# A change to a kernel

A Trainium2 kernel in Tile. Each change is traced through the code before it is run; then its result is given, and at the end why.

## The inputs

From the reference program:

~~~python
D_MODEL = 1024
BATCH = 1
SEQ = 1024
DEPTH = 2
D_MIX = D_MODEL
A_HEADS = 4
A_HEAD_DIM = 64
A_WIDTH = A_HEADS * A_HEAD_DIM
CHUNK = 128
B_HEADS = 8
B_HEAD_DIM = 64
B_WIDTH = B_HEADS * B_HEAD_DIM
DILATED_PAIRS = ((128, 1), (512, 4), (2048, 16))
ROT_DIM = B_HEAD_DIM // 4
ROPE_THETA = 500000.0
C_WIDTH = D_MIX - A_WIDTH - B_WIDTH
SSM_GROUP = 16
SSM_GROUPS = C_WIDTH // SSM_GROUP
SSM_STATE = 64
DT_MIN = 0.001
DT_MAX = 0.1
PROJ_WIDTH = 2 * A_WIDTH + 3 * B_WIDTH + C_WIDTH
N_EXPERTS = 16
N_EXPERT_GROUPS = 4
EXPERTS_PER_GROUP = N_EXPERTS // N_EXPERT_GROUPS
TOP_K = 2
D_EXPERT = D_MODEL // 2
MOE_BLOCK = 128
ALPHA = (2.0 * DEPTH) ** 0.25
BETA = (8.0 * DEPTH) ** -0.25
LN_EPS = 1e-5
NEG_INF = -1e30
kernel_name = 'hybrid_gmlp_dilated_s5_moe_deepnorm'
~~~

The reference program's inputs, by name, type and shape:

~~~text
x: float32 [1, 1024, 1024]
c: float32 [1, 1024]
positions: int32 [1, 1024]
ada_w: float32 [2, 1024, 6144]
ada_b: float32 [2, 6144]
w_in: float32 [2, 1024, 2304]
gm_ln_g: float32 [2, 256]
gm_ln_b: float32 [2, 256]
gm_ws: float32 [2, 4, 128, 128]
gm_bs: float32 [2, 4, 128]
ssm_lam_re: float32 [2, 16, 64]
ssm_lam_im: float32 [2, 16, 64]
ssm_log_dt: float32 [2, 16]
ssm_b_re: float32 [2, 16, 64, 16]
ssm_b_im: float32 [2, 16, 64, 16]
ssm_c_re: float32 [2, 16, 16, 64]
ssm_c_im: float32 [2, 16, 16, 64]
ssm_d: float32 [2, 16, 16]
glu_w: float32 [2, 256, 256]
glu_b: float32 [2, 256]
w_out: float32 [2, 1024, 1024]
ln1_g: float32 [2, 1024]
ln1_b: float32 [2, 1024]
router_w: float32 [1024, 16]
router_bias: float32 [16]
exp_w_gate: float32 [2, 16, 1024, 512]
exp_w_up: float32 [2, 16, 1024, 512]
exp_w_down: float32 [2, 16, 512, 1024]
ln2_g: float32 [2, 1024]
ln2_b: float32 [2, 1024]
~~~

## The kernel

This version passes the check below. Parts that the changes do not touch are left out, as marked.

~~~python
import math
from contextlib import ExitStack
from types import SimpleNamespace
import concourse.bass as bass
import concourse.tile as tile
from concourse import mybir
F32 = mybir.dt.float32
F32R = mybir.dt.float32r
I32 = mybir.dt.int32
AF = mybir.ActivationFunctionType
OP = mybir.AluOpType
AX = mybir.AxisListType
# ... lines 13 to 15 left out
T, D, DEPTH = 1024, 1024, 2
NT = T // 128
GRP, CH, ST = 16, 16, 64
NE, FE = 16, 512
# ... lines 20 to 59 left out
    def __init__(self, at=None):
        self.at = at
def _aps(xs):
    return [x for x in xs if isinstance(x, bass.AP)]
# ... lines 64 to 72 left out
        f, fl, kind = getattr(self._e, name), self._fl, self._kind
# ... lines 74 to 77 left out
class Flow:
    def __init__(self):
        self.now, self.seq, self.idle = 0.0, 0, 0.0
        self.tasks, self.live, self.back, self.key = [], {}, {}, {}
        self.busy = {"act": 0.0, "dve": 0.0, "pool": 0.0, "sp": 0.0, "dma": 0.0}
        self.ready, self.last, self.loose, self.filled = {}, {}, set(), {}
        self.most, self.has, self.of = {}, {}, {}
    def _start(self, kind, ins, outs):
        t = 0.0
        for x in ins + outs:
# ... lines 88 to 91 left out
        for x in outs:
            n = x.tensor.name
            if n not in self.loose and x.space != DRAM:
                t = max(t, self.last.get(n, 0.0))
        return t
    def _done(self, kind, ins, outs, end):
        for x in ins + outs:
            n = x.tensor.name
            self.last[n] = max(self.last.get(n, 0.0), end)
# ... lines 101 to 116 left out
    def note(self, kind, op, a, k):
# ... lines 118 to 123 left out
        ins = [x for x in aps if not any(x is o for o in outs)]
        scalars = any(isinstance(k.get(s), bass.AP) for s in ("bias", "scale")) or (
            op == "tensor_scalar" and len(ins) > 1) or "accum_out" in k
        t = max(self.busy[kind], self._start(kind, ins, outs))
        t += self.cost(kind, op, aps, scalars)
        self.busy[kind] = t
        self._done(kind, ins, outs, t)
        return t
    def dma(self, q, out, in_, ins=()):
        n = out.tensor.name
        outs = [] if self.last.get(n, 0.0) and self.last[n] == self.ready.get(n, (0.0, ""))[0] == self.filled.get(n) else [out]
        t = max(self.busy[q], self._start(q, [in_, *ins], outs))
        self.busy[q] = t = t + {"sp": 0.06, "act": 0.06, "pool": 1.05}[q]
        size = min(x.shape[0] * _free(x) for x in (out, in_))
        self.busy["dma"] = t = max(self.busy["dma"], t + 0.6) + size * 4 / 345e3
        self._done("dma", [in_, *ins], [out], t + 1.6)
        self.filled[n] = self.last[out.tensor.name]
        return t + 1.8
    def pe(self, us, out, ins, first=True):
        t = max(self.now, self._start("pe", ins, [out] if first else []))
        self.idle += t - self.now
        self.now = t = t + us
        self._done("pe", ins, [out], t)
    def on(self, *xs):
        return ("until", max(self.ready[x.tensor.name][0] + 0.2 for x in xs))
    def spawn(self, gen, prio=0):
        t = {"g": gen, "p": prio, "n": self.seq, "at": 0.0, "need": None, "send": None, "done": Event()}
        self.seq += 1
        self.tasks.append(t)
        self.tasks.sort(key=lambda t: (t["p"], t["n"]))
        return t["done"]
    def free(self, *tiles):
        for t in tiles:
            n = t.tensor.name
            k = self.key.pop(n)
            g = self.of.pop(n, None)
            if g:
                self.has[g] -= 1
            self.live[k] -= 1
            self.back.setdefault(k, []).append(self.last.get(n, 0.0))
    def _slots(self, t):
        out = []
        for pl in t["need"][1]:
# ... lines 167 to 170 left out
            out += [(x, i, pl) for i, x in enumerate(sorted(b))]
# ... lines 172 to 183 left out
    def _grant(self, t):
        _, _, shape, dt, m = t["need"]
        got = []
        for at, i, pl in self._slots(t)[:m or 1]:
# ... lines 188 to 199 left out
            self.last[n] = at
            got.append(tl)
        t["send"] = got if m else got[0]
    def run(self, until):
        while any(e.at is None for e in until):
# ... lines 205 to 213 left out
            else:
                assert soon is not None, ["no task can go on"] + [
# ... lines 216 to 221 left out
    def _step(self, t):
# ... lines 223 to 236 left out
        elif r[0] != "go":
            t["need"] = r
RAWS, UNITS, CHUNK = 2, 6, 1024
class Unit:
    def __init__(self, src, pools, n=512, after=None):
        self.src, self.pools, self.n, self.after = src, pools, n, after
# ... lines 243 to 249 left out
class Trunk:
    def __init__(self, ctx, tc, I, out):
        self.tc, self.nc, self.I, self.out = tc, tc.nc, I, out
        fl = self.fl = Flow()
        self.free = fl.free
# ... lines 255 to 257 left out
        self.wp = ctx.enter_context(tc.tile_pool(name="w", bufs=1))
        self.ps = ctx.enter_context(tc.tile_pool(name="ps", bufs=1, space=PSUM))
        self.dp = ctx.enter_context(tc.tile_pool(name="dram", bufs=1, space=DRAM))
# ... lines 261 to 267 left out
    def tile(self, pool, shape, dt, tag, bufs, m=None):
        return ("tile", [(pool, tag, bufs)], shape, dt, m)
    def dma(self, out, in_, q="sp"):
        {"sp": self.nc.sync, "act": self.nc.scalar, "pool": self.nc.gpsimd}[q].dma_start(out, in_)
        return self.fl.dma(q, out, in_)
# ... lines 273 to 285 left out
        return self.dma(dst, bass.AP(tensor=row.tensor, offset=row.offset,
                                     ap=[[0, dst.shape[0]], [1, dst.shape[-1]]]), q)
    def pace(self, us, kind="dve"):
        while self.fl.busy[kind] > self.fl.now + us:
            yield ("until", self.fl.busy[kind] - us)
    def calm(self):
        return self.pace(self.slack)
# ... lines 293 to 295 left out
    def rstd(self, tp, var, n=1, steps=False):
        v = self.v
        mk = lambda s, dt=F32: tp.tile([128, n], dt, name="rs_" + s, tag=f"rs_{s}{n}", bufs=self.small if n == 1 else 3)
# ... lines 299 to 321 left out
    def stats(self, tp, xs, width, junk=None, steps=False, act=False):
        n, nb = len(xs), max(1, width // 512)
        mv = tp.tile([128, n, 2], F32, name="bn_m", tag=f"bn_m{n}", bufs=self.small if n == 1 else 3)
        for j, x in enumerate(xs):
            if junk is not None and (j or n == 1 or act):
                s = tp.tile([128, 2], F32, name="bn_a", tag="bn_a", bufs=self.small)
                self.a.activation(junk, x, AF.Copy, accum_out=s[:, 0:1])
                self.a.activation(s[:, 1:2], s[:, 0:1], AF.Copy, scale=-1.0 / (32 * D))
                self.a.activation(mv[:, j, 0:1], s[:, 0:1], AF.Copy, scale=1.0 / D)
                self.a.activation(junk, x, AF.Square, bias=s[:, 1:2], scale=1.0 / 32, accum_out=mv[:, j, 1:2])
                if steps:
                    yield ("until", self.fl.ready[mv.tensor.name][0])
                continue
            st = tp.tile([128, nb, 6], F32, name="bn_s", tag="bn_s", bufs=self.small)
            for k in range(nb):
                self.v.bn_stats(st[:, k], x[:, k * (width // nb):(k + 1) * (width // nb)])
            self.v.bn_aggr(mv[:, j], st.rearrange("p a b -> p (a b)"))
            if steps:
                yield ("until", self.fl.busy["dve"])
        rs = yield from self.rstd(tp, mv[:, :, 1], n, steps)
        return [(mv[:, j, 0:1], rs[:, j:j + 1]) for j in range(n)]
    def affine(self, dst, x, st, scale, shift, tmp):
        self.v.scalar_tensor_tensor(tmp, x, st[0], scale, op0=OP.subtract, op1=OP.mult)
        self.v.scalar_tensor_tensor(dst, tmp, st[1], shift, op0=OP.mult, op1=OP.add)
    def affine_by(self, dst, x, st, scale, shift, tp):
        nm = tp.tile([128, 1], F32, name="nm", tag="nm", bufs=self.small)
# ... lines 348 to 365 left out
    def tr4(self, pb, xs, perm=None):
        for k, x in enumerate(xs):
# ... lines 368 to 371 left out
    def consts(self):
# ... lines 373 to 376 left out
        self.small = 4
# ... lines 378 to 389 left out
        self.rope = self.loose(cp.tile([128, 2, NT, 8], F32, name="rope"))
# ... lines 391 to 417 left out
        self.dma(R, bass.AP(tensor=self.dist.tensor, offset=self.dist.offset, ap=[[1, 128], [1, T]]), "act")
# ... lines 419 to 507 left out
    def param_loads(self, tp):
        I = self.I
        R = tp.tile([32, 2, 64], F32, name="R")
        for l in range(DEPTH):
            for w, n in enumerate(("ssm_lam_re", "ssm_lam_im")):
# ... lines 513 to 517 left out
        pos = tp.tile([128, NT], I32, name="pos")
        self.dma(pos, I["positions"].rearrange("o (t p) -> p (o t)", p=128), "act")
        return R, L0, pos
    def ssm_params(self, tp, R, L0, pos):
# ... lines 522 to 545 left out
        posf = tp.tile([128, NT], F32, name="posf")
# ... lines 547 to 603 left out
    def ssm_loads(self, l, tp):
        I = self.I
        tl = lambda s, sh: tp.tile(sh, F32, name="s_" + s, tag="s_" + s, bufs=1)
        B, Cn, Ds = tl("B", [128, 2, 8, 16]), tl("Cn", [128, 2, 2, 64]), tl("Ds", [16, 16, 16])
        for c, (bn, cn) in enumerate((("ssm_b_re", "ssm_c_re"), ("ssm_b_im", "ssm_c_im"))):
# ... lines 609 to 614 left out
    def ssm_setup(self, l, tp, B, Cn, Ds):
        v = self.v
        tl = lambda s, sh: tp.tile(sh, F32, name="s_" + s, tag="s_" + s, bufs=1)
# ... lines 618 to 634 left out
    def ssm_quarter(self, l, q, tp, Bb, C, Ds):
        v, S = self.g if l == 0 and q % 2 else self.v, self.ssm[l][q]
        tl = lambda s, sh: self.tile(tp, sh, F32, "s_" + s, 2 - l if s in ("W", "t9") else 1)
        g2 = slice(q * 2, q * 2 + 2)
        G = slice(l * 8 + q * 2, l * 8 + q * 2 + 2)
# ... lines 640 to 656 left out
        at = [self.dma(S[:, 3].rearrange("p (c k n) -> p c k n", c=2, k=2),
                       CA[:, :, :, 1:9].rearrange("p a b c d -> p a b (c d)"))]
# ... lines 659 to 689 left out
        sh = [128, 2, 8, 16]
        ub = [self.turn[1][:, c, :, G].rearrange("p k g -> p g k")[:, :, :, None].to_broadcast(sh) for c in range(2)]
        lb = [self.turn[0][:, c, :, G].rearrange("p k g -> p g k")[:, :, None, :].to_broadcast(sh) for c in range(2)]
        yield from self.cmul(two(Ev), ub, lb, t9[:, :, :8], v)
# ... lines 694 to 699 left out
    def ada_first(self):
        I, n = self.I, 1024
        wsrc = I["ada_w"][0].rearrange("(p k) n -> k p n", k=8)
        ws, at = [], {}
        for k in range(8):
            ws.append(self.loose((yield ("tile", self.slots, [128, 2, n], F32, None))))
# ... lines 706 to 718 left out
        def spread(h, c):
            t, ev = self.bc["sc" if h else "sh"]
# ... lines 721 to 734 left out
        for h, cs in parts:
            pb = yield self.bank("AY", len(cs))
            for k in range(8):
# ... lines 738 to 745 left out
                yield ("go",)
# ... lines 747 to 758 left out
    def ada(self, chunks, before, late=3.0, pe=True):
        yield ("wait", before)
        I, cp = self.I, self.cp
# ... lines 762 to 825 left out
    def row(self, tp, src, tag):
        t, ev = tp.tile([128, D], F32, name=tag, tag=tag, bufs=1), Event()
        def g():
            ev.at = self.bcast_load(t, src)
            yield ("go",)
# ... lines 831 to 834 left out
            yield ("wait", before[0])
        for u in units:
            if u.after:
                yield ("wait", u.after)
            if isinstance(u, Whole):
                u.tile = yield ("tile", u.pools, [128, 2 * CHUNK], F32, None)
                self.dma(u.tile.rearrange("p (k n) -> p k n", n=u.n), u.src())
                u.ready.at = self.fl.on(u.tile)[1]
                continue
            u.raw = yield ("tile", self.raws + u.more, [128, CHUNK], F32, None)
            if u.after:
                u.tile = yield ("tile", u.pools, [128, 2, CHUNK], F32R, None)
            self.dma(u.raw.rearrange("p (k n) -> p k n", n=u.n), u.src())
            u.loaded.at = self.fl.on(u.raw)[1]
    def splitter(self, units, before):
        if before:
            yield ("wait", before[1])
        for u in units:
            if isinstance(u, Whole):
                continue
            yield ("wait", u.loaded)
            if u.hold:
                yield ("wait", u.hold)
            if u.scale:
                g, last = u.scale
                yield ("wait", g.ready)
                r = u.raw.rearrange("p (k n) -> p k n", n=u.n)
                self.v.tensor_mul(r, r, g.tile[:, None, :].to_broadcast([128, CHUNK // u.n, u.n]))
                if last:
                    self.free(g.tile)
            if u.tile is None:
                u.tile = yield ("tile", u.pools, [128, 2, CHUNK], F32R, None)
            u.ready.at = self.split(u.tile[:, 0], u.tile[:, 1], u.raw)
            self.free(u.raw)
            yield ("go",)
    def weights(self, units):
        b = self.queue[-1] if self.queue else None
        self.queue.append((self.fl.spawn(self.loader(units, b), 0), self.fl.spawn(self.splitter(units, b), 1)))
    def transpose_in(self, i, h, last=None):
        t = self.hT[i] = yield ("tile", self.slots, [128, 2, 8, 128], F32R, None)
        for q in range(2):
            if last:
                yield from last(q)
            pb = yield self.bank()
            self.tr4(pb, [h[:, (q * 4 + k) * 128:(q * 4 + k + 1) * 128] for k in range(4)])
            o = slice(q * 4, q * 4 + 4)
            self.split(t[:, 0, o], t[:, 1, o], pb.rearrange("p (k n) -> p k n", k=4))
            self.free(pb)
            yield ("go",)
        self.hT_ready[i].at = self.fl.on(t)[1]
    def enter(self, l, tiles, tp, bc):
        n = len(tiles)
        xs = yield self.tile(tp, [128, D], F32, "x", 4, n)
        for i, x in zip(tiles, xs):
            self.dma(x, self.I["x"][0, i * 128:i * 128 + 128])
        yield self.fl.on(*xs)
        hs, junk = xs, tp.tile([128, D], F32, name="junk", tag="junk", bufs=1)
        st = yield from self.stats(tp, xs, D, junk if n > 1 else None)
        if n == 1:
            x, (mean, rs) = xs[0], st[0]
            yield ("wait", bc["sc"][1])
            self.v.scalar_tensor_tensor(x, x, mean, bc["sc"][0], op0=OP.subtract, op1=OP.mult)
            def shift(q):
                w = slice(q * 512, q * 512 + 512)
                yield ("wait", self.half[0][q])
                self.v.scalar_tensor_tensor(x[:, w], x[:, w], rs, bc["sh"][0][:, w], op0=OP.mult, op1=OP.add)
                if q == 1 and not tiles[0]:
                    self.shifted.at = self.fl.now
                yield self.fl.on(x)
            yield from self.transpose_in(tiles[0], x, shift)
            self.free(x)
            return
        for k in ("sc", "sh"):
            yield ("wait", bc[k][1])
        for k, x in enumerate(xs):
            if n > 1:
                yield from self.pace(1.0)
            self.affine(hs[k], x, st[k], bc["sc"][0], bc["sh"][0], hs[k])
            yield ("go",)
        for k, i in enumerate(tiles):
# ... lines 915 to 951 stand in the diff
        return [Unit(lambda u=u: src[u][:, :, c0:c0 + n], [(self.wp, "wu", UNITS)], n) for u in range(8 // kc)]
    def project(self, sets, last=False):
        for i in range(NT):
            yield ("wait", self.hT_ready[i])
            x = self.hT[i]
            for units, n, after in sets:
                kc = CHUNK // n
                pb = yield self.bank("A")
                for j, u in enumerate(units):
                    yield ("wait", u.ready)
                    for k in range(kc):
                        kk = j * kc + k
                        self.mm3(pb[:, :n], x[:, 0, kk], x[:, 1, kk], u.part(0, k), u.part(1, k), kk == 0, kk == 7)
                    if i == NT - 1:
                        self.free(u.tile)
                    if j % 2:
                        yield ("go",)
                after(i, pb)
            if last:
                self.free(x)
    def gmlp_setup(self, l, tp):
        I, v = self.I, self.v
        g = self.gm = {}
        mk = lambda s, sh: tp.tile(sh, F32, name="gm_" + s, tag="gm_" + s)
        wt, bs, lg, lb = (mk(*a) for a in (("wt", [128, 4, 128]), ("bs", [128, 4]), ("lg", [128, 256]), ("lb", [128, 256])))
        ws = yield self.tile(tp, [128, 512], F32, "uv", 2)
        w4 = ws.rearrange("p (h s) -> p h s", h=4)
        self.dma(w4, I["gm_ws"][l].rearrange("h t s -> t h s"))
        self.dma(bs, I["gm_bs"][l].rearrange("h t -> t h"))
        self.bcast_load(lg, I["gm_ln_g"][l])
        self.bcast_load(lb, I["gm_ln_b"][l])
        yield self.fl.on(ws)
        pb = yield self.bank()
        self.tr4(pb, [w4[:, h] for h in range(4)])
        v.tensor_mul(wt, pb.rearrange("p (a b) -> p a b", a=4), self.upper[:, None, :].to_broadcast([128, 4, 128]))
        self.free(pb, ws)
        g.update(wt=wt, bs=bs, lg=lg, lb=lb)
        self.pa_open.at = self.fl.now
    def gmlp(self, l, i, pb):
        yield ("wait", self.pa_open)
        v, g, tp = self.v, self.gm, self.pa
        uv = yield self.tile(tp, [128, 512], F32, "uv", 2)
        self.a.activation(uv, pb, AF.Gelu_apprx_tanh)
        self.free(pb)
        vv = uv[:, 256:512]
        t = yield self.tile(tp, [128, 256], F32, "gt", 2)
        yield self.fl.on(uv)
        st = yield from self.stats(tp, [vv], 256)
        self.affine(vv, vv, st[0], g["lg"], g["lb"], t)
        yield self.fl.on(uv)
        p2 = yield self.bank()
        for h in range(4):
            self.mm(p2[:, h * 64:h * 64 + 64], g["wt"][:, h], vv[:, h * 64:h * 64 + 64], True, True, 0.12)
        v.tensor_add(t.rearrange("p (h e) -> p h e", h=4), p2[:, 0:256].rearrange("p (h e) -> p h e", h=4),
                     g["bs"][:, :, None].to_broadcast([128, 4, 64]))
        v.tensor_mul(t, t, uv[:, 0:256])
        self.free(p2, uv)
        yield self.fl.on(t)
        p3 = yield self.bank()
        for k in range(2):
            self.tr(p3[:, k * 128:k * 128 + 128], t[:, k * 128:k * 128 + 128])
        at = yield self.tile(tp, [128, 2, 256], F32R, "at", 2)
        self.split(at[:, 0], at[:, 1], p3[:, 0:256])
        self.free(t, p3)
        yield self.fl.on(at)
        self.a_ready[i].at = self.mixed_out(l, 0, 2, i, at)
        self.free(at)
    def mixed_out(self, l, k, n, i, x, q="sp"):
        x = x.bitcast(F32).rearrange("p a (k t) -> p a k t", k=n)
        for a in range(2):
            t = self.dma(self.mixT[l][a, k * 128:(k + n) * 128, i * 128:i * 128 + 128].rearrange("(k p) t -> p k t", p=128),
                         x[:, a], q)
        return t
    def s_after(self, l, i, pb, tp):
        t = yield self.tile(tp, [128, 256], F32, "st", 2)
        self.a.activation(t, pb[:, 0:256], AF.Copy)
        self.free(pb)
        yield self.fl.on(t)
        self.s_ready[i].at = self.dma(self.sd[l][i * 128:i * 128 + 128], t)
        self.free(t)
# ... lines 1032 to 1059 left out
    def far_values(self, l):
        for c in range(2):
            t = self.vc[c] = self.loose((yield ("tile", self.slots, [128, 4, 512], F32, None)))
            n = 128 >> c
            self.vc_ready[c].at = self.dma(t[:n], self.vd[l][c * 512:c * 512 + 4 * n].rearrange("(m r) f -> m r f", r=4))
    def rotate(self, i, pb, scale, tp, dst=None):
# ... lines 1066 to 1097 left out
    def s5_quarter(self, l, q, U, Y, sp, ends):
        v = self.v
        fl = lambda a: a.rearrange("p a b -> p (a b)")
        mk = lambda n, sh: self.tile(sp, sh, F32, n, 2)
# ... lines 1102 to 1120 left out
        yield ("go",)
# ... lines 1122 to 1127 left out
        for c in range(2):
# ... lines 1129 to 1132 left out
            yield ("go",)
# ... lines 1134 to 1137 left out
        yield ("go",)
# ... lines 1139 to 1159 left out
    def s5(self, l, U, stack):
        I, v = self.I, self.v
        tp = self.pool(stack, "s5", "right")
# ... lines 1163 to 1174 left out
        for h in range(2):
            yT = U[:, h * 8:h * 8 + 8].rearrange("p g (j t) -> p (g j) t", t=8)
            yf.append(yT.rearrange("p j t -> p (j t)"))
            for q in range(2):
# ... lines 1179 to 1183 left out
                yield ("go",)
# ... lines 1185 to 1204 left out
        self.c_ready.at = t
    def attend(self, l, i, pr, kT, vt, P, O, tp, slot):
# ... lines 1207 to 1211 left out
        small = lambda s: tp.tile([128, 2], F32, name=s, tag=s, bufs=12)
        mx, sm = small("mx"), small("sm")
        pb = yield self.bank("AY", 2)
        hr = [slice(a * 64, a * 64 + 64) for a in range(2)]
        for a, r in enumerate(hr):
# ... lines 1217 to 1219 left out
        for a, r in enumerate(hr if far else ()):
# ... lines 1221 to 1236 left out
        at = [c * 128 for c in range((far + 3) // 4)]
        near = [fw + k * 128 for k in range(nb)]
        for a in range(2):
# ... lines 1240 to 1247 left out
            yield ("go",)
# ... lines 1249 to 1256 left out
        for k in range(nb):
            x = (len(at) + k) * 128
            for a, (hd, w) in enumerate(hw):
# ... lines 1260 to 1262 left out
        for c in range(len(at)):
            n = min(128, fw - c * 128)
            for a, (hd, w) in enumerate(hw):
# ... lines 1266 to 1270 left out
        yield ("go",)
# ... lines 1272 to 1275 left out
        if not self.b_left[i]:
            self.free(qt)
            oS = yield ("tile", self.slots, [128, 2, 512], F32R, None)
# ... lines 1279 to 1287 left out
    def attention(self, l, kT, vt, tp):
        ends = []
        for i in range(NT):
            yield ("wait", self.q_ready[i])
            O = yield self.tile(tp, [128, 4, 128], F32, "O", 2)
            for h in range(2):
                slot = yield ("tile", self.slots, [128, 4, 512], F32, None)
# ... lines 1295 to 1304 left out
    def route_consts(self, tp):
        nc, cp, v = self.nc, self.cp, self.v
        mk = lambda s, sh, dt=F32: cp.tile(sh, dt, name="rc_" + s)
        c = self.rc = {}
        it = tp.tile([128, 256], I32, name="rc_it")
        def iota(s, sh, pattern, base=0, mult=0):
            n = 1
            for d in sh[1:]:
                n *= d
            self.g.iota(it[:, :n] if len(sh) == 2 else it[:, :n].rearrange("p (a b) -> p a b", a=sh[1]),
                           pattern=pattern, base=base, channel_multiplier=mult)
            t = c[s] = mk(s, sh)
            v.tensor_copy(t if len(sh) == 2 else t.rearrange("p a b -> p (a b)"), it[:, :n])
        iota("i128", [128, 128], [[1, 128]])
        iota("tok", [128, NT], [[128, NT]], 1, 1)
# ... lines 1320 to 1328 left out
        for p, n in enumerate(CAPS):
# ... lines 1330 to 1336 left out
        for s in ("sc", "rank"):
            r[s] = mk(s, [128, NT, NE])
        r["e"] = mk("e", [128, NT, 2, NE], mybir.dt.bfloat16)
        r["cnt"] = mk("cnt", [128, NE])
        r["wts"] = mk("wts", [128, NT, 2])
# ... lines 1342 to 1344 left out
        r["hs"] = mk("hs", [128, 4, NE])
        r["ez"] = mk("ez", [128, NT])
        r["etw"] = mk("etw", [128, NT, 2])
# ... lines 1348 to 1357 left out
    def w_out(self, l):
# ... lines 1359 to 1361 left out
        for k, u in enumerate(units):
            u.scale = (gates[k // 4], k % 4 == 3)
        def load():
            for m, g in enumerate(gates):
# ... lines 1366 to 1371 left out
    def mix(self, l, i, units, last):
# ... lines 1373 to 1380 left out
        if last:
# ... lines 1382 to 1388 left out
        self.fl.spawn(self.mix_main(l, i, units, m, x, last), 5)
    def mix_x(self, l, i, x):
        self.dma(x, self.I["x"][0, i * 128:i * 128 + 128] if l == 0 else self.xres[i * 128:i * 128 + 128])
    def mix_main(self, l, i, units, m, x, last):
        pb = []
        m4 = m.rearrange("p a (k t) -> p a k t", k=8)
        for hf in range(2):
            b = yield self.bank("A")
            pb.append(b)
            for kh in range(4):
# ... lines 1399 to 1403 left out
                if last:
                    self.free(u.tile)
                if kh % 2:
                    yield ("go",)
        self.free(m)
        if last:
            self.mixed.at = self.fl.now
            self.fl.most["e"] = 8
        self.fl.spawn(self.mix_tail(l, i, pb, x, last), 2)
    def mix_tail(self, l, i, pb, x, last):
        v = self.v
        yield ("wait", self.mp_open)
        tp, bc = self.mp, self.mbc
# ... lines 1417 to 1424 left out
        yield ("wait", bc["lg"][1])
        yield ("wait", bc["lb"][1])
        yield self.fl.on(x)
        st = yield from self.stats(tp, [x], D, None, True)
        self.affine(x, x, st[0], bc["lg"][0], bc["lb"][0], x)
        yield self.fl.on(x)
        xa = yield self.tile(tp, [128, D], F32, "mxa", 2)
        if last:
            st = yield from self.stats(tp, [x], D, None, True)
            self.a.activation(xa, x, AF.Copy, scale=ALPHA)
        else:
            st = yield from self.stats(tp, [x], D, xa, True)
            self.a.activation(xa, x, AF.Copy, scale=ALPHA)
            yield self.fl.on(st[0][1])
        yield ("wait", bc["sc"][1])
        yield ("wait", bc["sh"][1])
        self.affine(x, x, st[0], bc["sc"][0], bc["sh"][0], x)
        yield self.fl.on(xa)
        self.dma(self.xa[l][i * 128:i * 128 + 128], xa)
        self.free(xa)
# ... lines 1445 to 1459 left out
        self.a.activation(self.rt["sc"][:, i], p[:, 0:NE], AF.Sigmoid)
# ... lines 1461 to 1472 left out
    def choose(self, j, tp):
        v, c, r = self.v, self.rc, self.rt
        mk = lambda s, *n: tp.tile([128, *n], F32, name="ch_" + s, tag="ch_" + s, bufs=1)
        sc, e12 = r["sc"][:, j:j + 4], r["e"][:, j:j + 4]
# ... lines 1477 to 1481 left out
        v.tensor_add(sel, sc, row(c["rb"]))
# ... lines 1483 to 1503 left out
        if j:
            v.tensor_add(n[:, 0], r["cnt"], r["hs"][:, 0])
# ... lines 1506 to 1513 left out
        v.tensor_mul(x, e12, sc[:, :, None, :].to_broadcast([128, 4, 2, NE]))
# ... lines 1515 to 1521 left out
        v.scalar_tensor_tensor(hr, rank, 256.0 if j else 128.0,
                               r["hs"][:, 2 if j else 3][:, None, :].to_broadcast([128, 4, NE]), op0=OP.is_ge, op1=OP.mult)
# ... lines 1524 to 1526 left out
    def choose_first(self, tp):
# ... lines 1528 to 1535 left out
        self.early_on.at = self.fl.on(r["eo"])[1]
        v.scalar_tensor_tensor(r["ec"], r["cnt"], 128.0 * EARLY, eh, op0=OP.min, op1=OP.mult)
        hs = r["hs"]
        v.tensor_scalar(x, pos, float(RANKED), None, op0=OP.is_equal)
        v.tensor_scalar(hs[:, 3], x, 128.0, None, op0=OP.mult)
        v.tensor_mul(hs[:, 2], r["cnt"], x)
        v.tensor_sub(hs[:, 0], hs[:, 3], hs[:, 2])
        v.tensor_scalar(hs[:, 2], hs[:, 2], -128.0, 0.0, op0=OP.add, op1=OP.max)
        v.tensor_scalar(x, x, -2.0 * T, None, op0=OP.mult)
        v.scalar_tensor_tensor(hs[:, 1], eh, -4.0 * T, x, op0=OP.mult, op1=OP.add)
    def first_slots(self, j, tp):
# ... lines 1547 to 1559 left out
        n, at = j + 4, j // 4 * EARLY
        z = mk("z", EARLY, NT)
# ... lines 1562 to 1586 left out
    def place(self, tp, xp):
        v, c, r = self.v, self.rc, self.rt
        mk = lambda s, sh, dt=F32: tp.tile(sh, dt, name="pl_" + s, tag="pl_" + s)
        tmp = lambda sh: tp.tile(sh, F32, name="pl_tmp", tag="pl_tmp%d" % (math.prod(sh) > 128 * 256), bufs=1)
# ... lines 1591 to 1593 left out
        pos, some = mk("pos", [128, 1, n]), mk("some", [128, n])
        v.tensor_add(some, cnt, r["hs"][:, 1])
# ... lines 1596 to 1608 left out
        v.scalar_tensor_tensor(ov, ov, 0.0, r["hs"][:, 2], op0=OP.max, op1=OP.add)
# ... lines 1610 to 1624 left out
        sl, s2 = mk("sl", [128, NT, NE]), mk("s2", [128, NT, NE])
        bc = lambda t: t[:, None, :].to_broadcast([128, NT, NE])
        v.tensor_tensor(sl, r["rank"], bc(r["ec"]), op=OP.is_ge)
        v.tensor_mul(sl, sl, bc(b0))
        v.tensor_add(sl, sl, r["rank"])
        v.tensor_tensor(s2, r["rank"], bc(ecap), op=OP.is_ge)
        v.tensor_mul(s2, s2, bc(d2))
        v.tensor_add(sl, sl, s2)
        sf, x = mk("sf", [128, 2 * NT]), tmp([128, NT, 2, NE])
        v.tensor_mul(x, sl[:, :, None, :].to_broadcast([128, NT, 2, NE]), r["e"])
# ... lines 1635 to 1646 left out
        self.ord_ready.at = self.fl.on(r["ord"])[1]
# ... lines 1648 to 1664 left out
        at = mk("at", [128, NBLK])
        v.tensor_copy(at, pb[:, :NBLK])
        self.to_row(r["idx"], at, tp, "pl_t")
        self.idx_ready.at = self.fl.on(r["idx"])[1]
# ... lines 1669 to 1671 left out
        self.wsl_ready.at = self.fl.on(r["wsl"])[1]
        self.free(pb)
        ic, b3, of = mk("ic", [128, NE]), tmp([128, NOVER, NE]), mk("of", [128, NOVER])
# ... lines 1675 to 1703 left out
    def early_units(self, l, places):
# ... lines 1705 to 1707 left out
        def load():
            yield ("wait", self.early_on)
            e = self.nc.sync.value_load(self.rt["eo"][0:1, 0:1], min_val=0, max_val=NE - 1)
            for j, u in enumerate(units):
# ... lines 1712 to 1725 left out
    def gather_first(self, l, h, evs, g_at, tp):
# ... lines 1727 to 1732 left out
        for b, ev in enumerate(evs):
# ... lines 1734 to 1737 left out
            ev.tile, ev.work, ev.last = x[:, b:b + 1], work[b], b == EARLY - 1
            yield from self.gathered(g, ev)
    def gathered(self, g, ev):
        gv = g.rearrange("p (f k) -> p k f", k=8)
        for q in range(2):
# ... lines 1743 to 1746 left out
            yield ("go",)
        self.free(g)
        ev.at = self.fl.on(ev.tile)[1]
# ... lines 1750 to 1754 left out
    def lanes_mm(self, o, x, us, xk, uk, start, stop):
        ps = [(0, 0)] if x.shape[1] == 1 else [(0, 0), (0, 1), (1, 0)]
        w = 128 // len(us)
        for i, (a, b) in enumerate(ps):
            for j, u in enumerate(us):
# ... lines 1760 to 1762 left out
    def expert(self, l, lanes, blocks, xes, ends, tp, early=False, keep=False, final=None):
# ... lines 1764 to 1766 left out
        for ln in lanes:
            for u in ln[2 * nu:]:
                u.uses = getattr(u, "uses", len(blocks))
        for w in range(2):
            pb = []
            for h in range(nu):
                us = [ln[w * nu + h] for ln in lanes]
                for j, b in enumerate(blocks):
# ... lines 1775 to 1780 left out
                    for k in range(kc):
                        self.lanes_mm(pb[j], xes[j].tile, us, h * kc + k, k, h + k == 0, h == nu - 1 and k == kc - 1)
                        if early:
                            yield ("go",)
                    if h == nu - 1:
# ... lines 1786 to 1795 left out
                        else:
# ... lines 1797 to 1802 left out
                            if not early or xes[j].last:
                                self.free(xes[j].tile)
                            ends.append(self.fl.spawn(self.down(l, lanes, b, hid[j], pb[j], tp, work, final), 4))
                    yield ("go",)
# ... lines 1807 to 1809 left out
    def down(self, l, lanes, b, hid, up, tp, work, final=None):
# ... lines 1811 to 1833 left out
        for h in range(nu):
            us = [ln[2 * nu + h] for ln in lanes]
            for u in us:
                yield ("wait", u.ready)
            for k in range(kc):
                for n in range(2):
                    kk = h * kc + k
                    self.lanes_mm(ys[n], hT, us, kk, k * 2 + n, kk == 0, kk == 3)
                    if nu == 2:
                        yield ("go",)
# ... lines 1844 to 1847 left out
            if h % 2:
                yield ("go",)
# ... lines 1850 to 1872 left out
        ix, xa = self.rt["eidx" if early else "idx"][:, b:b + 1], self.xa[l][:, :]
        if len(lanes) == 1:
            self.added.append(self.add_rows(xa, y, ix))
        else:
            self.add_rows(xa, y[0:64], ix[0:64])
            self.added.append(self.add_rows(xa, y, self.rt["idx2"][:, b - PAIRS:b - PAIRS + 1]))
# ... lines 1879 to 1883 left out
    def over(self, l):
        nc, v, tc, I, r = self.nc, self.nc.vector, self.tc, self.I, self.rt
        banks = yield self.bank("B", 2)
        n = nc.values_load(r["nov"][0:1, 0:1], min_val=0, max_val=NOVER)
        with ExitStack() as stk:
            tp = self.pool(stk, "over", "right")
            mk = lambda s, sh, dt=F32, b=1: tp.tile(sh, dt, name="ov_" + s, tag="ov_" + s, bufs=b)
            g2 = mk("g2", [128, D]) if l else self.g2[0]
            with tc.For_i(0, n, 1) as i:
# ... lines 1893 to 1903 left out
                def tr4(pb, xs):
                    for k, x in enumerate(xs):
# ... lines 1906 to 1912 left out
                for w, nm in enumerate(("exp_w_gate", "exp_w_up")):
# ... lines 1914 to 1941 left out
                if not l:
                    nc.gpsimd.indirect_dma_start(out=self.xa[l][:, :], in_=y, in_offset=None, compute_op=OP.add,
# ... lines 1944 to 1947 left out
    def over_end(self, l, y, mk, tp, ix):
        nc, v = self.nc, self.nc.vector
        at = bass.IndirectOffsetOnAxis(ap=ix, axis=0)
        x, xa = mk("x", [128, D]), self.xa[l][:, :]
        nc.gpsimd.indirect_dma_start(out=x, out_offset=None, in_=xa, in_offset=at)
        v.tensor_add(x, x, y)
        nc.gpsimd.indirect_dma_start(out=xa, in_=x, in_offset=None, out_offset=at)
        st, mv = mk("st", [128, 2, 6]), mk("mv", [128, 1, 2])
# ... lines 1956 to 1964 left out
        self.affine(y, x, (mv[:, 0, 0:1], rs[:, 0:1]), *self.lv_rows, y)
        nc.gpsimd.indirect_dma_start(out=self.out[0], in_=y, in_offset=None, out_offset=at, bounds_check=T - 1,
                                     oob_is_err=False)
    def leave_last(self, l, b, ys, wt, y, tp, written):
        v, x = self.v, self.last_x[b]
        first = b < NPLAN - 1
        lg, lb = self.lv_rows
        st = tp.tile([128, 2, 6], F32, name="lv_s", tag="lv_s", bufs=2)
        mv = tp.tile([128, 1, 2], F32, name="lv_m", tag="lv_m", bufs=2)
        for n in range(2):
# ... lines 1975 to 1978 left out
            if first:
                yield from self.pace(0.3)
# ... lines 1981 to 1983 left out
        if first:
            yield from self.pace(0.3)
        self.affine(x, x, (mv[:, 0, 0:1], rs[:, 0:1]), lg, lb, x)
# ... lines 1987 to 1991 left out
    def leave(self, l, tp, settled, written):
        self.fl.most["x"] = 6
        lg, lb = rows = yield self.tile(self.wp, [128, D], F32, "raw", RAWS, 2)
# ... lines 1995 to 1997 left out
        def two(i):
            yield ("wait", settled)
            x = yield ("tile", self.xslots, [128, 2, D], F32, None)
            for k in range(2):
                self.dma(x[:, k], self.xa[l][(i + k) * 128:(i + k + 1) * 128])
            yield self.fl.on(x)
            xs = [x[:, 0], x[:, 1]]
            junk = yield self.tile(tp, [128, D], F32, "g", 3)
            st = yield from self.stats(tp, xs, D, junk, True, True)
            self.free(junk)
            for k in range(2):
                yield from self.pace(0.3)
                self.affine(xs[k], xs[k], st[k], lg, lb, xs[k])
                yield ("until", self.fl.busy["dve"] + 0.2)
                self.dma(self.out[0, (i + k) * 128:(i + k + 1) * 128], xs[k])
            self.free(x)
        all_ = [self.fl.spawn(two(i), 4.5) for i in range(0, NT, 2)]
        for e in all_:
            yield ("wait", e)
        written.at = self.fl.now
    def leave_block(self, l, b, tp, settled):
        yield ("wait", settled)
        x = self.last_x[b] = yield ("tile", self.xslots, [128, D], F32, None)
        self.gather_rows(x, self.xa[l][:, :], self.rt["idx"][:, b:b + 1])
    def prep(self, st, tp, loads, sets):
        yield from self.masks(tp)
        yield from self.ssm_params(tp, *loads)
        st.close()
        with ExitStack() as st:
            yield from self.spread_masks(self.pool(st, "mk", "right"))
        with ExitStack() as st:
            rp = self.pool(st, "rc", "right")
            z = rp.tile([128, 512], F32, name="zero")
            self.g.memset(z, 0.0)
            yield self.fl.on(z)
            for l in range(DEPTH):
                for q in range(4):
                    self.dma(self.ssm[l][q][:, 2], z)
            self.route_consts(rp)
        yield from self.calm()
        with ExitStack() as st:
            yield from self.ssm_setup(0, self.pool(st, "setup", "right"), *sets)
        with ExitStack() as st:
            z = self.pool(st, "zero", "right").tile([128, D], F32, name="zero")
            self.g.memset(z, 0.0)
            yield self.fl.on(z)
            for t in (*self.xa, *self.h2):
                self.dma(t[T:T + 128], z)
        self.slack = 5.0
    def emit(self):
        fl, dp = self.fl, self.dp
        self.modrow = dp.tile([DEPTH, 6 * D], F32, name="modrow")
        two = lambda n, sh: [dp.tile(sh, F32, name=f"{n}{l}") for l in range(DEPTH)]
        self.sd, self.vd = two("sd", [T, 256]), two("vd", [768, 512])
        self.mixT = [dp.tile([2, D, T], F32, name=f"mixT{l}") for l in range(DEPTH)]
        self.xa, self.h2 = two("xa", [T + 128, D]), two("h2", [T + 128, D])
        self.xres = dp.tile([T, D], F32, name="xres")
        self.dist = dp.tile([128 * 9], F32, name="dist")
        self.ssm = [[dp.tile([128, 4, 512], F32, name=f"ssm{l}{q}") for q in range(4)] for l in range(DEPTH)]
        self.ssm_ready = [[Event() for q in range(4)] for l in range(DEPTH)]
        self.ada_ready = [[Event() for n in range(12)] for l in range(DEPTH)]
        self.wpools, self.raws = [(self.wp, "wu", UNITS)], [(self.wp, "raw", RAWS)]
        fl.most = {"w": 5, "x": 4, "m": 1, "e": 2}
        self.consts()
        self.front(0)
        self.w_first = self.first_units(0)
        self.hs = ExitStack()
        self.slots = [(self.pool(self.hs, "hT", "right"), "hT", NT)]
        self.wslots, self.xslots, self.mslots, self.eslots = ([(*self.slots[0], g)] for g in "wxme")
        b = self.begin(0)
        for l in range(DEPTH):
            b = self.layer(l, b)
    def first_units(self, l):
        return [self.w_in(l, 1536), self.w_in(l, 2048, 256), self.w_in(l, 0)]
    def front(self, l):
        I = self.I
        self.lv, self.ln_s = ExitStack(), ExitStack()
        self.vt_open = Event()
        if not l:
            self.open_vt(0)
        ln = self.ln = self.pool(self.ln_s, "ln", "right" if l else "left")
        self.bc = bc = {}
        if l:
            bc["lg"], bc["lb"] = self.row(ln, I["ln2_g"][l - 1], "lg"), self.row(ln, I["ln2_b"][l - 1], "lb")
            bc["sc"], bc["sh"] = self.mod(ln, l, 1, "sc"), self.mod(ln, l, 0, "sh")
        else:
            self.shifted = Event()
            self.half = [[Event(), Event()] for _ in range(2)]
            bc["sc"], bc["sh"] = ((ln.tile([128, D], F32, name=n), Event()) for n in ("sc", "sh"))
    def open_vt(self, at):
        self.vt = self.loose(self.pool(self.lv, "vt", "left").tile([128, NT, 512], F32, name="vt"))
        self.vt_open.at = at
    def begin(self, l):
        fl, I = self.fl, self.I
        ev = lambda n=NT: [Event() for _ in range(n)]
        self.a_ready, self.b_ready, self.q_ready, self.k_ready = ev(), ev(), ev(), ev()
        self.hT_ready, self.s_ready, self.mix_done, self.chosen = ev(), ev(), ev(), ev(2)
        self.c_ready, self.b_left, self.left, self.late_left = Event(), [4] * NT, [4, 4], 2 * NT
        self.pa_open, self.kq_open, self.at_open, self.s5_go = ev(4)
        self.vc, self.vc_ready = [None] * 2, ev(2)
        self.hT, self.q = [None] * NT, [None] * NT
# ... lines 2099 to 2104 stand in the diff
            st, sb = ExitStack(), ExitStack()
            sets = self.ssm_loads(0, self.pool(sb, "ssm_in", "right"))
# ... lines 2107 to 2113 stand in the diff
        uk, uq = self.w_in(l, 1024), self.w_in(l, 512)
        if l == 0:
            fl.spawn(self.ada_first(), -1)
            for u in uq:
                u.hold = self.s5_go
            for u in uv:
                u.more, u.hold = self.wpools, self.shifted
            self.weights([u for us in self.w_first for u in us] + uk + uq)
            fl.spawn(self.ada([(0, n) for n in range(4, 12)], self.hT_ready[1]), 4)
            b.sb, b.prep = sb, fl.spawn(self.prep(st, tp, loads, sets), 4)
        else:
            fl.spawn(self.ada([(1, n) for n in range(6, 12)], self.hT_ready[3], 3.0, False), 4)
            for u in uk:
                u.hold = self.s5_go
            self.weights(uk + uq)
        tails, gm, qk, vs = [], [], [], []
        task = lambda to, f, *a: to.append(fl.spawn(f(*a), 3))
        def first():
            yield from self.project([(uv, 512, lambda i, pb: task(vs, self.v_after, l, i, pb)),
                                     (us, 256, lambda i, pb: task(tails, self.s_after, l, i, pb, ln))])
        def second():
            yield ("wait", m1)
            yield from self.project([(ua, 512, lambda i, pb: task(gm, self.gmlp, l, i, pb))])
        def keys():
            yield ("wait", m2)
            yield from self.project([(uk, 512, lambda i, pb: task(qk, self.k_after, i, pb))])
        def queries():
            yield ("wait", mk)
            yield from self.project([(uq, 512, lambda i, pb: task(qk, self.q_after, i, pb))], True)
        m1 = fl.spawn(first(), 6 if l else 5)
        m2 = fl.spawn(second(), 5)
        mk = fl.spawn(keys(), 5)
        mq = fl.spawn(queries(), 5)
        def left():
            yield ("wait", m2)
            for e in gm:
                yield ("wait", e)
            pa_s.close()
            self.pq = self.pool(kq_s, "pq", "left")
            self.kT = self.loose(self.pool(kq_s, "kT", "left").tile([128, 4, T], F32, name="kT"))
            self.kq_open.at = fl.now
        b.ins, b.m1, b.mq, b.left, b.tails, b.qk, b.vs = ins, m1, mq, left, tails, qk, vs
        return b
    def layer(self, l, b):
        fl, I = self.fl, self.I
        ev = lambda n=NT: [Event() for _ in range(n)]
        lu, lk, at_s = (ExitStack() for _ in range(3))
        pa_s, kq_s, prep, sb, ins, m1, mq, left, tails, qk, vs = (
            b.pa_s, b.kq_s, b.prep, b.sb, b.ins, b.m1, b.mq, b.left, b.tails, b.qk, b.vs)
        fl.run(ins + [m1])
        fl.run(tails)
        self.ln_s.close()
        pa = self.pa = self.pool(pa_s, "pa", "left")
        fl.spawn(self.gmlp_setup(l, pa), 1)
        fl.spawn(left(), 0)
        if l == 0:
            fl.run([prep])
            sb.close()
        U = self.loose(self.pool(lu, "U", "right").tile([128, 16, 128], F32, name="U"))
        with ExitStack() as st:
            fl.run([fl.spawn(self.s_turn(l, U, self.pool(st, "S0", "right")), 1)])
        fl.run([fl.spawn(self.s5(l, U, lk), 3)])
        lk.close()
        lu.close()
        self.att = self.pool(at_s, "att", "right")
        self.at_open.at = fl.now
        uo = self.w_out(l)
        self.mp_open, self.late, self.mixed = ev(3)
        if l == 0:
            fl.spawn(self.ada([(1, n) for n in range(6)], self.mixed, 3.0, False), 4)
        for u in uo[4:]:
            u.after = self.late
        self.weights(uo)
        def out():
            for i in range(NT):
                yield from self.mix(l, i, uo, i == NT - 1)
        fl.spawn(out(), 2)
        fl.run([self.kq_open, *vs])
        fl.spawn(self.far_values(l), 1)
        fl.run([fl.spawn(self.attention(l, self.kT, self.vt, self.att), 2), mq])
# ... lines 2194 to 2200 left out
        self.mp_open.at = fl.now
        bc = self.mbc = {k: (mp.tile([128, D], F32, name=k), Event()) for k in ("lg", "lb", "sc", "sh")}
        def rows():
            for k, r in (("lg", I["ln1_g"][l]), ("lb", I["ln1_b"][l])):
                bc[k][1].at = self.bcast_load(bc[k][0], r)
            for k, i in (("sc", 4), ("sh", 3)):
                for n in (2 * i, 2 * i + 1):
                    yield ("wait", self.ada_ready[l][n])
                bc[k][1].at = self.bcast_load(bc[k][0], self.modrow[l, i * D:(i + 1) * D])
# ... lines 2210 to 2243 left out
        with ExitStack() as st:
# ... lines 2245 to 2265 left out
            settled = self.settled = ev(3)
# ... lines 2267 to 2272 left out
            last = []
            def settle():
# ... lines 2275 to 2279 left out
                settled[1].at = max(self.added)
                if not l:
                    for k in range(2):
                        while len(last) <= k:
                            yield ("until", fl.now + 1.0)
                        yield ("wait", last[k])
                        settled[2 * k].at = max(self.added)
                        first_down.at = first_down.at or fl.now
            def halves():
                for k in range(2):
                    yield from self.expert(l, [ue[HALVES]], bh[k:k + 1], xh[k:k + 1], last, tp, keep=not k,
# ... lines 2291 to 2313 left out
            else:
                runs.append(fl.spawn(self.leave(l, tp, settled[1], written), 0))
                runs += [fl.spawn(self.leave_block(l, b, tp, settled[1]), 0) for b in bh]
            fl.run(runs)
            fl.run(ends + last)
# ... lines 2319 to 2324 left out
        self.hs.close()
# ... lines 2326 to 2335 left out
    arrays, I = {}, {}
# ... lines 2337 to 2339 left out
        I[name] = nc.dram_tensor(f"in_{name}_dram", a.shape, mybir.dt.from_np(a.dtype), kind="ExternalInput").ap()
# ... lines 2341 to 2347 left out
~~~

## The check

Each version is built for the chip and then run in the instruction-level simulator with its race detector on. The run must end, and the outputs must be finite and agree with the reference within bounds. A version can fail by a data race, a semaphore race, a deadlock, NaN or inf, wrong values, a read of memory that it has not written, or a refusal by the build. The simulator fills memory that was never written with NaN and refuses most reads of bytes that still belong to an earlier tile. Tile gives a tile its slot at its first write; tiles of one tag take their slots in the order in which the code first writes them, while other ready work may be reordered; a deadlock over slots is found when the kernel is built.

## Change 1, to the kernel above

~~~diff
--- before.py
+++ after.py
@@ -915,37 +915,29 @@
             yield self.fl.on(hs[k])
             yield from self.transpose_in(i, hs[k])
             self.free(hs[k])
-    def enter_on(self, l, tiles, tp, bc):
-        n = len(tiles)
-        last = tiles[0] >= NT // 2
-        yield ("wait", self.settled[2 if last else 0])
-        x = yield ("tile", self.slots, [128, 2, D], F32, None)
-        xs = [x[:, k] for k in range(n)]
-        for k, i in enumerate(tiles):
-            self.dma(xs[k], self.xa[l - 1][i * 128:i * 128 + 128])
-        hs = yield self.tile(tp, [128, D], F32, "t", 2, n)
+    def enter_on(self, l, i, tp, bc):
+        yield ("wait", self.settled[i * 2 // NT * 2])
+        x2 = yield ("tile", self.slots, [128, 2, D], F32, None)
+        x, junk = x2[:, 0], x2[:, 1] if i % 2 else None
+        self.dma(x, self.xa[l - 1][i * 128:i * 128 + 128])
         yield self.fl.on(x)
-        st = yield from self.stats(tp, xs, D, hs[-1] if n > 1 else None)
+        st = yield from self.stats(tp, [x], D, junk)
         for k in ("lg", "lb"):
             yield ("wait", bc[k][1])
-        for k in range(n):
-            yield from self.pace(0.6)
-            self.affine(xs[k], xs[k], st[k], bc["lg"][0], bc["lb"][0], xs[k])
+        yield from self.pace(0.6)
+        self.affine(x, x, st[0], bc["lg"][0], bc["lb"][0], x)
         yield self.fl.on(x)
-        for k, i in enumerate(tiles):
-            self.dma(self.xres[i * 128:i * 128 + 128], xs[k])
-        st = yield from self.stats(tp, xs, D, hs[-1] if n > 1 else None)
+        self.dma(self.xres[i * 128:i * 128 + 128], x)
+        st = yield from self.stats(tp, [x], D, junk)
         for k in ("sc", "sh"):
             yield ("wait", bc[k][1])
-        for k in range(n):
-            yield from self.pace(0.6)
-            self.affine(hs[k], xs[k], st[k], bc["sc"][0], bc["sh"][0], hs[k])
-            yield ("go",)
-        self.free(x)
-        for k, i in enumerate(tiles):
-            yield self.fl.on(hs[k])
-            yield from self.transpose_in(i, hs[k])
-            self.free(hs[k])
+        h = yield self.tile(tp, [128, D], F32, "t", 2)
+        yield from self.pace(0.6)
+        self.affine(h, x, st[0], bc["sc"][0], bc["sh"][0], h)
+        self.free(x2)
+        yield self.fl.on(h)
+        yield from self.transpose_in(i, h)
+        self.free(h)
     def w_in(self, l, c0, n=512):
         kc = CHUNK // n
         src = self.I["w_in"][l].rearrange("(h k p) n -> h p k n", k=kc, p=128)
@@ -2099,6 +2091,7 @@
         pa_s, kq_s = ExitStack(), ExitStack()
         b = SimpleNamespace(pa_s=pa_s, kq_s=kq_s, prep=None, sb=None)
         if l:
+            self.small = NT
             self.front(l)
         ln, bc = self.ln, self.bc
         if l == 0:
@@ -2107,7 +2100,7 @@
             tp = self.pool(st, "prm", "right")
             loads = self.param_loads(tp)
         if l:
-            ins = [fl.spawn(self.enter_on(l, t, ln, bc), 4.4 + t[0] / 100) for t in ((0,), (1,), (2, 3), (4, 5), (6, 7))]
+            ins = [fl.spawn(self.enter_on(l, i, ln, bc), 4.4 + i / 100) for i in range(NT)]
         else:
             ins = [fl.spawn(self.enter(l, t, ln, bc), t[0]-2) for t in ((0,), (1,), (2, 3), (4, 5), (6, 7))]
         uv, us, ua = self.w_first
~~~

### Trace

**Step 1. The diff, in order.**
- Hunk 1, `enter_on`: the argument is one tile index `i` instead of a tuple. One `self.slots` tile `x2` of `[128, 2, D]` is taken per `i`. Its half 0 is the data, and its half 1 is the junk buffer for odd `i`. `h` (tag `t`, 2 bufs) is requested after the second `stats` instead of before the first. `x2` is freed by its own name.
- Hunk 2, `begin`: `self.small = NT`, so 8 where it was 4, set before `self.front(l)` for l = 1. It governs tags `bn_m1`, `bn_a`, `bn_s`, `rs_*1` and `nm`.
- Hunk 3: eight tasks, priorities 4.4 to 4.47, in place of five.

**Step 2. Event index.** For `self.settled[i * 2 // NT * 2]`, i = 0 gives 0. i = 3 gives 6 // 8 = 0, so 0. i = 4 gives 8 // 8 = 1, so 2, and i = 7 gives 14 // 8 = 1, so 2. The old form gave 0 for tiles 0 to 3 and 2 for tiles 4 to 7. The indices are identical, and `settled = ev(3)` covers index 2.

**Step 3. The conditional.** `x, junk = x2[:, 0], x2[:, 1] if i % 2 else None` binds the conditional to the second element only. So x is `[128, 1024]` for each i, and junk is None for 0, 2, 4, 6 and `x2[:, 1]` for 1, 3, 5, 7. Is half 1 ever read before it is written? It appears only as the output of `activation(junk, x, ...)`. For even i it is neither written nor read.

**Step 4. The statistics paths.** With n = 1 and a junk buffer, `junk is not None and (j or n == 1 or act)` holds, so ScalarE runs. The sum S goes to `s[:, 0:1]`, and -S/(32D) goes to `s[:, 1:2]`. The mean is S/D. The last call accumulates ((x - mean)/32)^2, which is the sum of squares over 1024 and therefore the variance for D = 1024. Without junk, `bn_stats` takes two 512-wide pieces and `bn_aggr` fills `mv[:, 0]`. Both write the two columns that `rstd` and `affine` read. The junk write touches bytes 4096 to 8191 of the slot, while the data is in 0 to 4095, so x survives. The values agree with the old ones up to rounding.

**Step 5. In-place affine and xres.** The first affine has dst = tmp = x, and its mean and rs come from separate tiles. The DMA to `xres` reads x, and nothing writes x afterwards. The second affine reads x and writes h. The junk write in the second `stats` touches only the other half. Tile tracks these accesses and makes the semaphores, and no hand-made order has been removed.

**Step 6. Can the eight `hT` slots run out for good?** First trip: tasks 0 to 3 pass `settled[0]` and take up to four slots. Each task then needs rows `lg`, `lb`, `sc` and `sh`, which do not depend on another entering tile. It next takes `t`, runs affine, calls `self.free(x2)`, and only then does `transpose_in` ask for a slot. A task therefore owns at most one slot, as `x2` or as `hT[i]`. Middle: tiles 0 to 3 own four, the same final count as before. Last: tiles 4 to 7 bring the total to eight, against NT = 8. Layer 0's expert tiles may still hold some slots, but they are released by their own consumers, and none of the printed ones waits for an entering tile. The first-half peak rises from what (0), (1), (2, 3) took as data to four, no more than the four `hT` tiles that must fit anyway.

**Step 7. Tag `t`.** Is there a hold-and-wait loop between `t` (2) and the slots? A task waiting for `t` holds `x2`. A task holding `t` frees its own `x2` after a `pace`, then needs one slot and one bank. At most two tasks hold `t`, and each has returned a slot. If a layer 0 task takes that slot, it is returned later. The loop is broken by `self.free(x2)` standing before `transpose_in`. The old paired request for two `t` tiles is gone, which removes one place for blocking.

**Step 8. Small tags.** These come from `tp.tile` directly, without a grant from `Flow`, so too many live ones would be a build-time deadlock. After `stats` each task holds one `bn_m1` and one `rs_*1` across `yield ("wait", bc[k][1])`. Eight tasks may all stand there, which makes eight live tiles, and four bufs would have failed. `self.small = NT` gives eight. A task calls its second `stats` only after its first affine is written, so at most seven others are live then. The tile scheduler takes slots from the free ones, so an old long-lived tile does not block its neighbours. `bn_s` and `bn_a` die inside one `stats` call, since `steps` is False. The middle lines of `rstd` are left out.

**Step 9. Does one pool see one tag with both 4 and 8 bufs?** The assignment precedes `self.front(l)`, which makes layer 1's `ln`. `pa` and `mp` are opened anew in `layer(1)`. Layer 0's `mix_tail` uses the old `mp`, and the printed layer 0 expert code has no `stats` call. `leave` and `leave_last` run for the last layer, and `choose` uses `bufs=1`. The exact place of the `begin(1)` call is left out.

**Step 10. Space.** In `ln`, the two-wide tags `bn_m2` and `rs_*2` (3 bufs each) vanish and the one-wide tags gain four. Each is a few bytes padded to a small unit, so the net change is well under 1 KiB. `pa`, `mp` and the last expert pool of layer 1 gain at most about 1 KiB each. The totals cannot be formed from the printed lines.

**Step 11. Names and engines.** `self.fl.on(x)` goes through `x.tensor.name`, which is `x2`'s. `free(x2)` pops the key granted under that name, once. The lambda-free list in `begin` passes an int, which `transpose_in(i, h)` and the row slices accept. `hT_ready[i]` is set once for each of 0 to 7. No new instruction kind or PSUM operand appears. `self.ln_s.close()` comes after `fl.run(ins + [m1])`, so `ln` outlives all eight tasks.

**Step 12. Weighing.** No fault was found. The riskiest new access is the eighth concurrent `bn_m1`/`rs_*1` tile, closed by `self.small = NT`. Next comes the junk write beside live data, closed by the disjoint halves of `x2`. What remains is SBUF room in layer 1's pools and the unseen place of `begin(1)`. The forecast is a pass.

Verdict before the run: it passes the check (chance of passing: 80 in 100).

### Result

The version passed the check.

## Why change 1 passed

A near version deadlocked:

~~~text
DeadlockException: Deadlock detected!
Tile bn_m_10061 (needed by I-10065, InstActivation from kernel.py::75) is waiting for a slot of tag 'bn_m1' of pool 'ln' (bufs=4); all of that tag's slots are held by bn_m_10027, bn_m_10043, bn_m_9928, bn_m_9944.
If the tiles on a line above must be live at the same time, raise bufs= for their tag or give some of them another tag.
  line 2334, in kernel: with tile.TileContext(nc) as tc, ExitStack() as ctx:
~~~

From that version to this one:

~~~diff
--- before.py
+++ after.py
@@ -2092,4 +2092,5 @@
         b = SimpleNamespace(pa_s=pa_s, kq_s=kq_s, prep=None, sb=None)
         if l:
+            self.small = NT
             self.front(l)
         ln, bc = self.ln, self.bc
~~~

The change makes five entering tasks into eight, each with its own one-wide statistics tiles. `stats` allocates `bn_m1` straight from the pool with `bufs=self.small`, so `Flow` grants nothing and does not hold a task back. After `stats` the mean column is still needed by `affine`. Before that stand the waits for `lg`/`lb` or `sc`/`sh`, `self.pace(0.6)` and, the second time, the grant of `t` with only 2 bufs. Other tasks can run their `stats` in those gaps, so up to eight `bn_m1` tiles can be live.

The near version kept 4. Its message shows four `bn_m` tiles holding every slot of `bn_m1` in pool `ln`, with a fifth needed by an `InstActivation`. That fits the junk path, where ScalarE first writes `mv` (likely an odd tile). The message does not name the holders' pending readers. They are likely the `affine` calls, standing behind the fifth tile's write in the written order.

`self.small = NT` gives 8 slots, at most one per task, and stands before `self.front(l)`. The rule, that tiles of one tag live at once need that many bufs, comes from the message.

On a chip. No chip run of this version is shown, and a pass in the simulator leaves that open.

The trace in hindsight. The forecast was right, and step 8 decided it: eight tasks, eight live tiles, `self.small = NT`. Step 8 names only the row waits as the gap; the second `stats` result is also held across the `t` grant and the pace, and the count of eight still holds. Steps 8 and 9 rested on left-out lines: the `rs_` tiles in the middle of `rstd`, and the place of the `begin(1)` call. Step 10's sizes were estimates. The pass settles the SBUF room, the slot and `t` loops of steps 6 and 7, and the eight bufs for the `rs_*1` tags under this build's order. Other schedules were not run.

To carry over. When a change splits grouped tasks into more concurrent ones, count how many tiles of each tag can be live between first write and last use, read or write, across every yield, and compare that with `bufs`. Look first at tags allocated directly from the pool, which the kernel's own slot bookkeeping does not limit.
